# A change to a kernel

A Trainium2 kernel in Tile. Each change is traced through the code before it is run; then its result is given, and at the end why.

## The inputs

From the reference program:

~~~python
D_MODEL = 1024
BATCH = 1
SEQ = 512
DEPTH = 1
DILATED_GROUPS = ((128, 1), (512, 4), (2048, 16))
N_ATT_GROUPS = 3
ATT_HEADS_PER_GROUP = 4
ATT_HEAD_DIM = 128
ATT_WIDTH = N_ATT_GROUPS * ATT_HEADS_PER_GROUP * ATT_HEAD_DIM
ATT_OUT_WIDTH = ATT_HEADS_PER_GROUP * ATT_HEAD_DIM
ATT_Q_BLOCK = 128
ROPE_THETA = 500000.0
ROPE_DIMS = ATT_HEAD_DIM // 4
MLSTM_HEADS = 4
MLSTM_WIDTH = D_MODEL
MLSTM_HEAD_DIM = MLSTM_WIDTH // MLSTM_HEADS
MLSTM_CHUNK = 64
CONV_WIDTH = 4
D_FF = ((8 * D_MODEL // 3 + 127) // 128) * 128
RMS_EPS = 1e-6
COL_SIZES = (ATT_WIDTH, ATT_WIDTH, ATT_WIDTH, 2 * MLSTM_WIDTH, MLSTM_WIDTH, MLSTM_WIDTH,
             MLSTM_HEADS, MLSTM_HEADS, D_MODEL, D_MODEL)
IN_WIDTH = 3 * ATT_WIDTH + 4 * MLSTM_WIDTH + 2 * MLSTM_HEADS + 2 * D_MODEL
DEPTH_2 = 2
N_MIXERS = 2
N_HEADS = 16
HEAD_DIM = 64
N_KV_HEADS = 4
GROUP = N_HEADS // N_KV_HEADS
IDX_HEADS = 8
IDX_DIM = 64
TOPK_MAX = 256
Q_BLOCK = 128
ROPE_THETA_2 = 10000.0
CONV_WIDTH_2 = 3
def setup_inputs(seed=0):
    out = dict(first_inputs(seed))
    for name, value in second_inputs(seed + 1).items():
        if name != "x":
            out[name + "_2"] = value
    return out
def setup_inputs(seed=0):
    import zlib
    import numpy as np
    out = dict(_drawn_inputs(seed))
    spreads = {}
    factors = {'conv_b': 8.0,
     'mlstm_i_bias': 64.0,
     'ffn2_post_g': 3.201,
     'norm1_g_2': 6.359,
     'norm2_g_2': 8.0,
     'attn_q_norm_g_2': 8.0,
     'attn_k_norm_g_2': 8.0,
     'idx_k_ln_g_2': 8.0,
     'idx_k_ln_b_2': 8.0}
    for name, (base, spread) in spreads.items():
        noise = np.random.default_rng([zlib.crc32(name.encode()), seed]).standard_normal(out[name].shape)
        drawn = base * np.exp(spread * noise) if base else spread * noise
        out[name] = __import__('jax').numpy.asarray(drawn.astype(out[name].dtype))
    for name, factor in factors.items():
        out[name] = (out[name] * factor).astype(out[name].dtype)
    return out
~~~

## The kernel

This version passes the check below. Parts that the changes do not touch are left out, as marked.

~~~python
import math
from contextlib import ExitStack
import numpy as np
import concourse.bass as bass
import concourse.tile as tile
from concourse import mybir
from concourse._compat import with_exitstack
F32 = mybir.dt.float32
F32R = mybir.dt.float32r
BF = mybir.dt.bfloat16
I32 = mybir.dt.int32
AF = mybir.ActivationFunctionType
ALU = mybir.AluOpType
AX = mybir.AxisListType
P = 128
S = 512
D = 1024
ND = D // P
NT = S // P
DFF = 2816
EPS = 1e-6
NEG = -1e30
STAGES = ("ffn1", "mix", "ffn2", "dsa", "ffn3", "conv", "ffn4")
MIX_COLS = {}
# ... lines 25 to 29 left out
DSA_COLS = {"q": 0, "k": 1024, "v": 1280, "qi": 1536, "ki": 2048, "wi": 2112}
C_ID, C_INV, C_PERM, C_ZSEL, C_EXP, C_MASK, C_ROPC, C_ROPS, C_END = (
    0, 128, 130, 258, 458, 714, 1866, 2378, 2890)
C_KEEP = C_PERM
# ... lines 34 to 60 left out
class Weights:
    NRAW, NHL = 3, 4
    def __init__(self, nc, raw_pool, hl_pool, plan):
        self.nc, self.rp, self.hp = nc, raw_pool, hl_pool
        self.units = []
        self.chunks = []
        for key, src, kt, cols, subs in plan:
            self.chunks.append((src, kt, cols, len(self.units) + len(subs)))
            for s in subs:
                self.units.append((key, len(self.chunks) - 1, s))
        self.raw = {}
        self.parts = {}
        self.n_load = self.n_split = self.n_take = self.n_done = 0
        self.pool_lo = False
    def _load(self):
        src, kt, cols, _ = self.chunks[self.n_load]
        t = self.rp.tile([P, kt, cols], F32, tag="raw", name=f"raw{self.n_load}")
        self.nc.sync.dma_start(t, src)
        self.raw[self.n_load] = t
        self.n_load += 1
    def _loads(self):
        whole = 0
        if self.n_split < len(self.units):
            whole = self.units[self.n_split][1]
        else:
            whole = len(self.chunks)
        while self.n_load < min(len(self.chunks), whole + self.NRAW):
            self._load()
    def pump(self, most=None):
# ... lines 90 to 93 left out
        while self.n_split < limit:
# ... lines 95 to 98 left out
            hi = self.hp.tile(shape, F32R, tag="whi", name=f"whi{self.n_split}")
            lo = self.hp.tile(shape, F32R, tag="wlo", name=f"wlo{self.n_split}")
# ... lines 101 to 106 left out
    def take(self, key):
        if self.n_split <= self.n_take:
            self.pump()
        assert self.units[self.n_take][0] == key, (self.units[self.n_take][0], key)
        got = self.parts.pop(self.n_take)
        self.n_take += 1
        return got
    def done(self, n=1):
        self.n_done += n
        self.pump()
def chunk_T(key, w, k0, kt, c0, cols):
    src = w[k0 * P:(k0 + kt) * P, c0:c0 + cols].rearrange("(k p) c -> p k c", p=P)
    subs = [(0, kt, c, min(c + P, cols)) for c in range(0, cols, P)]
    return (key, src, kt, cols, subs)
def chunk_N(key, w, k0, kt, c0, cols):
    src = w[k0 * P:(k0 + kt) * P, c0:c0 + cols].rearrange("(k p) c -> p k c", p=P)
    subs = [(k, k + 2, 0, cols) for k in range(0, kt, 2)]
    return (key, src, kt, cols, subs)
HALVES = ((0, 12), (12, 10))
def plan_ffn(n, wg, wu, wd):
    plan = []
    for t0, nt in HALVES:
        for c in range(t0, t0 + nt, 2):
            plan.append(chunk_T(n, wg, 0, ND, c * P, 256))
            plan.append(chunk_T(n, wu, 0, ND, c * P, 256))
        for c in range(0, D, 256):
            plan.append(chunk_T(n, wd, t0, nt // 2, c, 256))
            plan.append(chunk_T(n, wd, t0 + nt // 2, nt // 2, c, 256))
    return plan
def plan_mix(A):
    w = A["w_in"][0]
    C = MIX_COLS
    plan = []
    for g in range(3):
        plan += [chunk_N("mix", w, k, 4, C["v"] + 512 * g, 512) for k in (0, 4)]
    for hh in range(4):
        for n in ("q", "k"):
            plan += [chunk_T("mix", w, 0, ND, C[n] + 512 * g + P * hh, P) for g in range(3)]
    def qk(n):
        return [chunk_T("mix", w, 0, ND, C["qk"] + o + 256 * n, 256) for o in (0, 1024)]
    plan += [chunk_T("mix", w, 0, ND, C["ga"] + 256 * n, 256) for n in range(4)]
    plan += qk(0)
    for g in range(2):
        plan += [chunk_N("mix", w, k, 4, C["vm"] + 512 * g, 512) for k in (0, 4)]
    for n in range(1, 4):
        plan += qk(n)
    plan += [chunk_T("mix", A["w_att_branch"][0], 0, 4, P * d, 256) for d in range(0, ND, 2)]
    for n in range(4):
        plan.append(chunk_T("mix", w, 0, ND, C["om"] + 256 * n, 256))
    for d in range(0, ND, 2):
        plan.append(chunk_T("mix", w, 0, ND, C["gm"] + P * d, 256))
        plan.append(chunk_T("mix", A["w_mlstm_branch"][0], 0, ND, P * d, 256))
    for d in range(0, ND, 2):
        plan.append(chunk_T("mix", A["w_out"][0], 0, ND, P * d, 256))
    return plan
def plan_dsa(A):
    w = A["attn_w_in_2"][0]
    C = DSA_COLS
    plan = [chunk_T("dsa", w, 0, ND, C["qi"] + 256 * c, 256) for c in range(2)]
    plan.append(chunk_T("dsa", w, 0, ND, C["ki"], 72))
    plan += [chunk_T("dsa", w, 0, ND, C["k"], 256), chunk_T("dsa", w, 0, ND, C["v"], 256)]
    plan += [chunk_T("dsa", w, 0, ND, C["q"] + 256 * c, 256) for c in range(4)]
    plan += [chunk_T("dsa", A["attn_w_out_2"][0], 0, ND, 256 * c, 256) for c in range(4)]
    return plan
def plan_conv(A):
    w = A["conv_w_in_2"][0]
    plan = []
    for d in range(0, ND, 2):
        for n in (1, 2, 0):
            plan.append(chunk_T("conv", w, 0, ND, D * n + P * d, 256))
    plan += [chunk_T("conv", A["conv_w_out_2"][0], 0, ND, 256 * c, 256) for c in range(4)]
    return plan
@with_exitstack
def body(ctx: ExitStack, tc: tile.TileContext, A: dict, consts: bass.AP, out: bass.AP,
# ... lines 181 to 184 left out
    cp = ctx.enter_context(tc.tile_pool(name="cst", bufs=1))
    bp = ctx.enter_context(tc.tile_pool(name="big", bufs=1))
    rawp = ctx.enter_context(tc.tile_pool(name="raw", bufs=Weights.NRAW))
    hlp = ctx.enter_context(tc.tile_pool(name="hl", bufs=Weights.NHL))
    tp = ctx.enter_context(tc.tile_pool(name="tmp", bufs=4))
    sp = ctx.enter_context(tc.tile_pool(name="side", bufs=2))
    sp1 = ctx.enter_context(tc.tile_pool(name="side1", bufs=2))
    cl = ctx.enter_context(tc.tile_pool(name="col", bufs=8))
    pmm = ctx.enter_context(tc.tile_pool(name="pmm", bufs=4, space=bass.MemoryType.PSUM))
    pbg = ctx.enter_context(tc.tile_pool(name="pbg", bufs=1, space=bass.MemoryType.PSUM))
    uniq = [0]
    def nm(s):
        uniq[0] += 1
        return f"{s}_{uniq[0]}"
    def big(tag, dt=F32, shape=(P, S)):
        return bp.tile(list(shape), dt, tag=tag, name=nm(tag))
    def tmp(shape=(P, S), dt=F32):
        return tp.tile(list(shape), dt, tag="t", name=nm("t"))
    def side(tag, shape, dt=F32):
        return sp.tile(list(shape), dt, tag=tag, name=nm(tag))
    def colt(shape=(P, 4)):
        return cl.tile(list(shape), F32, tag="col", name=nm("col"))
    def pm():
        return pmm.tile([P, S], F32, tag="mm", name=nm("mm"))
    def pb(tag):
        return pbg.tile([P, 1024], F32, tag=tag, name=nm(tag))
    plan = []
# ... lines 212 to 225 left out
    W = Weights(nc, rawp, hlp, plan)
# ... lines 227 to 231 left out
    cst = cp.tile([P, C_KEEP], F32, tag="cst", name="cst")
    nc.scalar.dma_start(cst, consts[:, 0:C_KEEP])
    ident = cst[:, C_ID:C_ID + P]
    masks = cp.tile([P, 1152], BF, tag="masks", name="masks")
    nc.gpsimd.dma_start(masks, consts[:, C_MASK:C_MASK + 1152])
    dram = ctx.enter_context(tc.tile_pool(name="dram", bufs=1, space=bass.MemoryType.DRAM))
    inv_col, sgn_col = cst[:, C_INV:C_INV + 1], cst[:, C_INV + 1:C_INV + 2]
    W.pump()
    ones = cp.tile([P, P], F32, tag="ones", name="ones")
    nc.vector.memset(ones, 1.0)
    mhalf = cp.tile([P, 4], F32, tag="mhalf", name="mhalf")
    nc.vector.memset(mhalf, -0.5)
    rowsA = tmp((P, P))
    at = 0
# ... lines 246 to 263 left out
    gb = cp.tile([P, 1], F32, tag="gb", name="gb")
# ... lines 265 to 267 left out
    cA = cp.tile([P, P], F32, tag="cA", name="cA")
    cB = cp.tile([P, P], F32, tag="cB", name="cB")
    for rows, cols in ((rowsA, cA), (rowsB, cB)):
        ps = pm()
        nc.tensor.transpose(ps[:, :P], rows, ident)
        nc.vector.tensor_copy(cols, ps[:, :P])
    def gcol(n, d, n_cols=1):
        c = colA[n] + d
        return cA[:, c:c + n_cols]
    half_post = {}
    for n in ("ffn1_post_g", "ffn2_post_g"):
        half_post[n] = cp.tile([P, ND], F32, tag="h" + n, name="h" + n)
        nc.vector.tensor_scalar(half_post[n], gcol(n, 0, ND), 0.5, None, op0=ALU.mult)
    X = [big(f"X{d}") for d in range(ND)]
    table = [None]
    def act(o, i, f, **kw):
        want = "nle" if f in (AF.Exp, AF.Ln) else "silu" if f == AF.Silu else "sig" if f == AF.Sigmoid else "sin" if f == AF.Sin else None
        if want is not None and want != table[0]:
            if want == "nle":
                nc.scalar.preload_act_table_set("natural_log_exp_and_others")
            table[0] = want
        nc.scalar.activation(o, i, f, **kw)
    csilu = cp.tile([P, ND], F32, tag="csilu", name="csilu")
    act(csilu, cB[:, 64:72], AF.Silu)
    class Sums:
        def __init__(self, tag):
            self.tag = tag
            self.n = 0
        def add(self, t, final, eng=None):
            if self.n == 0:
                self.acc = side("acc", (P, S))
                nc.scalar.activation(self.acc, t, AF.Square)
            else:
                sq = side("sq", (P, S))
                nc.scalar.activation(sq, t, AF.Square)
                if final:
                    self.sq = sq
                else:
                    (eng or nc.vector).tensor_tensor(self.acc, self.acc, sq, op=ALU.add)
            self.n += 1
        def columns(self):
            ps = self.ps = pb("A")
            for i, t in enumerate((self.acc, self.sq)):
                for j in range(NT):
                    nc.tensor.matmul(ps[:, P * j:P * (j + 1)], t[:, P * j:P * (j + 1)], ones,
                                     start=(i == 0 and j == 0), stop=(i == 1), skip_group_check=True)
            v, y, z = colt(), colt(), colt()
            nc.vector.tensor_scalar(v, ps[:, 0:S:P], 1.0 / D, EPS, op0=ALU.mult, op1=ALU.add)
# ... lines 316 to 320 left out
        def spread(self):
            ps = self.ps
            for j in range(NT):
                nc.tensor.matmul(ps[:, S + P * j:S + P * (j + 1)], self.r[:, j:j + 1].to_broadcast([P, P]),
                                 ident, start=True, stop=True)
            return ps[:, S:2 * S]
        def rstd(self):
            self.columns()
            return self.spread()
    def mm3(ps, whi, wlo, hhi, hlo, start, stop):
        nc.tensor.matmul(ps, whi, hhi, start=start, stop=False)
        nc.tensor.matmul(ps, whi, hlo, start=False, stop=False)
        nc.tensor.matmul(ps, wlo, hhi, start=False, stop=stop)
    side_work = []
    slow_work = []
    deferred = []
    def step():
        todo, deferred[:] = deferred[:], []
        for f in todo:
            f()
        if side_work:
            try:
                next(side_work[0])
            except StopIteration:
                side_work.pop(0)
    n_slow = [0]
    def slow_step():
        n_slow[0] += 1
        for _ in range(2 if n_slow[0] % 6 == 0 else 1):
            if slow_work and not side_work:
                try:
                    next(slow_work[0])
                except StopIteration:
                    slow_work.pop(0)
    def finish_side():
        while side_work or deferred:
            step()
    def one_T(key, rhs, m=P):
        hi, lo = W.take(key)
        ps = pm()
        n = len(rhs)
        for k in range(n):
            mm3(ps[:m], hi[:, k, :], lo[:, k, :], rhs[k][0], rhs[k][1], k == 0, k == n - 1)
        return ps
    def proj_T(key, n, rhs, evac, group=0, m=P, late=None, got=None):
        K = len(rhs)
        if group:
            parts = [W.take(key) for _ in range(group)]
            pss = [pm() for _ in range(group)]
            cut = K - 3
            for k in range(cut):
                for (hi, lo), ps in zip(parts, pss):
                    mm3(ps, hi[:, k, :], lo[:, k, :], rhs[k][0], rhs[k][1], k == 0, False)
            for c, ((hi, lo), ps) in enumerate(zip(parts, pss)):
                for k in range(cut, K):
                    mm3(ps, hi[:, k, :], lo[:, k, :], rhs[k][0], rhs[k][1], False, k == K - 1)
                if late is None:
                    evac(c, ps)
                else:
                    if c == 0:
                        late.columns()
                    if c == group - 2:
                        got(late.spread())
                        for b in range(c):
                            evac(b, pss[b])
                    if c >= group - 2:
                        evac(c, ps)
                W.done()
        for c in range(group, n):
            ps = one_T(key, rhs, m)
            step()
            evac(c, ps)
            W.done()
            slow_step()
    def proj_N(key, kt, lhs, evac, mids=()):
        pss = [pm() for _ in range(NT)]
        for k0 in range(0, kt, 2):
            hi, lo = W.take(key)
            order = [(k, j) for k in range(k0, k0 + 2) for j in range(NT)]
            if k0 + 2 == kt:
                order = [(k, j) for j in range(NT) for k in range(k0, k0 + 2)]
            for k, j in order:
                ahi, alo = lhs(k, j)
                s, e = k == 0, k == kt - 1
                nc.tensor.matmul(pss[j], ahi, hi[:, k - k0, :], start=s, stop=False)
                nc.tensor.matmul(pss[j], ahi, lo[:, k - k0, :], start=False, stop=False)
                nc.tensor.matmul(pss[j], alo, hi[:, k - k0, :], start=False, stop=e)
                if e and j < len(mids) and mids[j]:
# ... lines 409 to 414 left out
        W.done()
    def split(hi, lo, src):
        nc.scalar.copy(hi, src)
        nc.vector.tensor_tensor(lo, src, hi.bitcast(F32), op=ALU.subtract)
    def h_tiles():
        return [(big(f"H{d}", F32R), big(f"L{d}", F32R)) for d in range(ND)]
    xs = [None]
    def x_done(d):
        if d == 0:
            xs[0] = Sums("x")
        xs[0].add(X[d], d == ND - 1, nc.gpsimd if d < 5 else nc.vector)
    def gain_only(n):
        H = h_tiles()
        def make(d):
            hi, lo = H[d]
            g = gcol(n, d)
            nc.scalar.activation(hi, X[d], AF.Copy, scale=g)
            nc.vector.scalar_tensor_tensor(lo, X[d], g, hi.bitcast(F32), op0=ALU.mult, op1=ALU.subtract)
        return H, make
    def to_sbuf(ps, tag):
        t = big(tag)
        nc.scalar.copy(t, ps)
        return t
    def normed(gains, shift=None):
        H = h_tiles()
        R = xs[0].rstd()
# ... lines 441 to 456 left out
    def ffn(key, H, late, down):
        R = None
        def got(ps):
            nonlocal R
            R = to_sbuf(ps, "R")
# ... lines 462 to 464 left out
            def evac(c, ps):
                q, up, i = c // 4, (c % 4) // 2, c % 2
                if not up:
                    s = tmp()
                    if late is not None:
                        nc.vector.tensor_tensor(s, ps, R, op=ALU.mult)
                        act(s, s, AF.Silu)
                    else:
                        act(s, ps, AF.Silu)
                    sil[2 * q + i] = s
                else:
                    s = sil.pop(2 * q + i)
                    nc.vector.tensor_tensor(s, s, ps, op=ALU.mult)
                    if late is not None:
                        nc.gpsimd.tensor_tensor(s, s, R, op=ALU.mult)
                    split(*acts[2 * q + i], s)
# ... lines 481 to 495 left out
    def post_norm(F, sums, gains, make=None):
        R = sums.rstd()
        Rs = to_sbuf(R, "R")
        for d in range(ND):
            if d % 2:
                nc.gpsimd.tensor_tensor(F[d], F[d], Rs, op=ALU.mult)
            else:
                nc.vector.tensor_tensor(F[d], F[d], R, op=ALU.mult)
            nc.vector.scalar_tensor_tensor(X[d], F[d], gains(d), X[d], op0=ALU.mult, op1=ALU.add)
            if make:
                make(d)
            x_done(d)
    def ffn_block1(n, H, following):
        F = [None] * ND
        sums = Sums("f")
        def down(half, d, ps):
            if half == 0:
                F[d] = big(f"F{d}")
                nc.scalar.copy(F[d], ps)
            else:
                nc.vector.tensor_tensor(F[d], F[d], ps, op=ALU.add)
                sums.add(F[d], d == ND - 1, nc.gpsimd if d < 5 else nc.vector)
# ... lines 518 to 520 left out
        H, make = gain_only(following) if following else (None, None)
# ... lines 522 to 524 left out
    arow = cp.tile([P, P], F32, tag="arow", name="arow")
    modc = cp.tile([P, 96], F32, tag="modc", name="modc")
    gsc = cp.tile([P, 4, ND], F32, tag="gsc", name="gsc")
    def modulation(layers=(0, 1)):
        todo = [(layer, cg, k) for layer in layers for cg in range(8) for k in range(ND)]
        loaded = {}
        def load(i):
            if i < len(todo):
                layer, cg, k = todo[i]
                loaded[i] = side("ada_w", (P, 768))
                nc.gpsimd.dma_start(loaded[i], A["ada_w_2"][layer, k * P:(k + 1) * P, 768 * cg:768 * (cg + 1)])
        waiting = []
        def reduce(layer, cg, acc):
            ps = pb("A")
            nc.tensor.matmul(ps[0:1, 0:512], ones[:, 0:1], acc[:, 0:512], start=True, stop=True)
            nc.tensor.matmul(ps[0:1, 512:768], ones[:, 0:1], acc[:, 512:768], start=True, stop=True)
            for h in range(2):
                row = side("sq", (P, S))
                nc.scalar.copy(row[0:1, 0:384], ps[0:1, 384 * h:384 * (h + 1)])
                r0 = 48 * layer + 6 * cg + 3 * h
                nc.sync.dma_start(arow[r0:r0 + 3, :], row[0:1, 0:384])
        load(0)
        for i, (layer, cg, k) in enumerate(todo):
            load(i + 1)
            w = loaded.pop(i)
            if k == 0:
                acc = sp1.tile([P, 768], F32, tag="wide", name=nm("wide"))
# ... lines 552 to 554 left out
            if k == 1 and waiting:
                reduce(*waiting.pop())
            if k == ND - 1:
                waiting.append((layer, cg, acc))
            yield
        while waiting:
            reduce(*waiting.pop())
    def modulation_end():
        br = tmp((96, P))
        nc.sync.dma_start(br, A["ada_b_2"].rearrange("l (r p) -> (l r) p", p=P))
        nc.vector.tensor_tensor(br, arow[0:96], br, op=ALU.add)
        ps = pm()
        nc.tensor.transpose(ps[:, 0:96], br, ident[0:96, 0:96])
        nc.vector.tensor_copy(modc, ps[:, 0:96])
        for layer in range(2):
            for i, n in enumerate(("norm1_g_2", "norm2_g_2")):
                sc = modc[:, 48 * layer + 24 * i + 8:48 * layer + 24 * i + 16]
                nc.vector.scalar_tensor_tensor(gsc[:, 2 * layer + i, :], sc, 1.0,
                                               gcol(n, ND * layer, ND), op0=ALU.add, op1=ALU.mult)
    def mod(layer, what, d):
        c = 48 * layer + 8 * what + d
        return modc[:, c:c + 1]
    def ada_norm(layer, i):
        return normed(lambda d: gsc[:, 2 * layer + i, d:d + 1], lambda d: mod(layer, 3 * i, d))
    def gated(layer, i):
        def add(d, ps):
            nc.vector.scalar_tensor_tensor(X[d], ps, mod(layer, 3 * i + 2, d), X[d], op0=ALU.mult,
                                           op1=ALU.add)
        return add
    final_stage = stages[-1]
    def give(d):
        ps = pb("B")
        for j in range(NT):
            nc.tensor.transpose(ps[:, P * j:P * (j + 1)], X[d][:, P * j:P * (j + 1)], ident)
        o = tmp((P, NT, P))
        nc.scalar.copy(o, ps[:, 0:S])
        nc.sync.dma_start(out[0, :, P * d:P * (d + 1)].rearrange("(j p) c -> p j c", p=P), o)
    def ffn_block2(key, layer, is_last):
        H = ada_norm(layer, 1)
        add = gated(layer, 1)
        def down(half, d, ps):
            add(d, ps)
            if half:
                if is_last:
                    give(d)
                else:
                    x_done(d)
        ffn(key, H, None, down)
    def conv_block(layer):
        H = ada_norm(layer, 0)
        add = gated(layer, 0)
        Z = [(big(f"U{2 * i}", F32R), big(f"U{2 * i + 1}", F32R)) for i in range(ND)]
        hold = {}
        def evac(c, ps):
            dp, what, i = c // 6, (c % 6) // 2, c % 2
            d = 2 * dp + i
            if what == 0:
                hold[i] = tmp()
                nc.scalar.copy(hold[i], ps)
            elif what == 1:
                t = hold[i]
                nc.vector.tensor_tensor(t, t, ps, op=ALU.mult)
                y = tmp()
                c0 = colA["conv_w_2"]
                w = [cA[:, c0 + ND * j + d:c0 + ND * j + d + 1] for j in range(3)]
                nc.scalar.activation(y, t, AF.Copy, scale=w[2])
                nc.vector.scalar_tensor_tensor(y[:, 1:], t[:, :S - 1], w[1], y[:, 1:], op0=ALU.mult, op1=ALU.add)
                nc.vector.scalar_tensor_tensor(y[:, 2:], t[:, :S - 2], w[0], y[:, 2:], op0=ALU.mult, op1=ALU.add)
                hold[i] = y
            else:
                y = hold.pop(i)
                nc.vector.tensor_tensor(y, y, ps, op=ALU.mult)
                split(*Z[d], y)
        proj_T("conv", 24, H, evac, group=4)
        def evac_out(d, ps):
            add(d, ps)
            x_done(d)
        proj_T("conv", ND, Z, evac_out)
    def rstd_wide(out, v, t, scale, bias):
        act(t, v, AF.Ln, scale=scale, bias=bias)
        act(out, t, AF.Exp, scale=-0.5)
    def mixer(H, following):
        xsum = xs[0]
        keep = dram.tile([ND, P, S], F32, name="keep_x")
# ... lines 639 to 643 left out
        acol = cp.tile([P, NT, 4], F32, tag="acol", name="acol")
        gates_out = {}
        def gate_rows():
# ... lines 647 to 669 left out
            M = t2[0:4]
# ... lines 671 to 684 left out
        rcol = cp.tile([P, 2, 4], F32, tag="rcol", name="rcol")
        def norms():
            norm["R"] = R = to_sbuf(xsum.spread(), "R")
            nc.vector.tensor_copy(rcol[:, 0], xsum.r)
            ps = pb("B")
            for r in range(4):
                nc.tensor.transpose(ps[:, P * r:P * (r + 1)], R[:, r:S:4], ident)
            nc.vector.tensor_copy(rcol[:, 1], ps[:, 0:S:P])
# ... lines 693 to 698 left out
        R = norm["R"]
# ... lines 700 to 706 left out
        ps = pm()
# ... lines 708 to 713 left out
        QK = {}
        def att_heads(hh):
# ... lines 716 to 735 left out
            def transposed(pr):
                ps = pb("B")
                for b in range(6):
                    nc.tensor.transpose(ps[:, P * b:P * (b + 1)], pr[:, P * b:P * (b + 1)], ident)
                pt = sp1.tile([P, 768], F32, tag="wide", name=nm("wide"))
                nc.scalar.copy(pt, ps[:, 0:768])
                return ps[:, 768:896], pt
            def values(r, ps, pt):
                vs = [va[0, x] for x in range(4)] + [va[1, r], va[2, r]]
                for b, v in enumerate(vs):
                    nc.tensor.matmul(ps, v[:, vc], pt[:, P * b:P * (b + 1)], start=(b == 0), stop=(b == 5))
                hi, lo = att[hh]
                nc.scalar.copy(hi[:, r:S:4], ps)
                nc.vector.tensor_tensor(lo[:, r:S:4], ps, hi.bitcast(F32)[:, r:S:4], op=ALU.subtract)
# ... lines 750 to 762 left out
            def evac(c, ps, hh=hh):
                t = QK[hh][c]
                nc.vector.tensor_tensor(t.rearrange("p (r n) -> p n r", r=4), ps.rearrange("p (n r) -> p n r", r=4),
                                        R.rearrange("p (n r) -> p n r", r=4), op=ALU.mult)
                x1 = t[0:32]
                t1, t2 = side("acc", (P, S)), side("sq", (P, S))
                nc.vector.stream_shuffle(t2[0:32], x1, [(i + 16) % 32 for i in range(32)])
                nc.gpsimd.tensor_tensor(t1[0:32], x1, ropc[0:32], op=ALU.mult)
                nc.gpsimd.tensor_tensor(t2[0:32], t2[0:32], rops[0:32], op=ALU.mult)
                nc.vector.tensor_tensor(x1, t1[0:32], t2[0:32], op=ALU.add)
# ... lines 773 to 776 left out
        def evac_ga(d, ps):
            part[d] = big(f"X{d}")
            nc.vector.tensor_tensor(part[d], ps, R, op=ALU.mult)
        proj_T("mix", ND, H, evac_ga)
        def att_gates():
            for d in range(ND):
                act(part[d], part[d], AF.Sigmoid)
                if d % 4 == 3:
                    yield
        side_work.append(att_gates())
        qk = {}
        def qk_tile(n, i, is_k):
            o = 4 * n + i + 2 * is_k
            return big(f"U{o}" if o < 12 else f"U{o + 8}")
        def evac_qk(n):
            def evac(c, ps):
                is_k, i = c // 2, c % 2
                t = 8 * is_k + 2 * n + i
                x, y = tmp(), qk_tile(n, i, is_k)
                w = [cB[:, 16 * j + t:16 * j + t + 1] for j in range(4)]
                b = gcol("conv_b", t)
                nc.vector.tensor_tensor(x, ps, R, op=ALU.mult)
                nc.scalar.activation(y, x, AF.Identity, scale=w[3], bias=b)
                for sh in (1, 2, 3):
                    nc.vector.scalar_tensor_tensor(y[:, sh:], x[:, :S - sh], w[3 - sh], y[:, sh:],
                                                   op0=ALU.mult, op1=ALU.add)
                qk[n, is_k, i] = y
# ... lines 804 to 831 left out
            def score(ps, o, j):
                for i in range(2):
                    nc.tensor.matmul(ps[:, o:o + S - P * j], k[i][:, P * j:P * (j + 1)], q[i][:, P * j:],
                                     start=(i == 0), stop=(i == 1))
            def weigh(t, ps):
                nc.vector.scalar_tensor_tensor(t, ps, 1.0 / 16.0, t, op0=ALU.mult, op1=ALU.mult)
# ... lines 838 to 894 left out
        def sig(c, ps):
            s = gated_by[c] = tmp()
            nc.vector.tensor_tensor(s, ps, R, op=ALU.mult)
            act(s, s, AF.Sigmoid)
        proj_T("mix", ND, att, lambda d, ps: nc.vector.tensor_tensor(part[d], part[d], ps, op=ALU.mult))
        finish_side()
        ML = [None] * ND
        def evac_o(d, ps):
            n, i = d // 2, d % 2
            s = tmp()
            nc.vector.tensor_tensor(s, ps, R, op=ALU.mult)
            act(s, s, AF.Sigmoid)
            nc.vector.tensor_tensor(s, s, ml_raw[n][i], op=ALU.mult)
            tags = [(0, 1), (1, 1)] if i == 0 else [(0, 0), (1, 0)]
            def tag(j, is_k):
                o = 4 * n + j + 2 * is_k
                return f"U{o}" if o < 12 else f"U{o + 8}"
            ML[d] = (big(tag(*tags[0]), F32R), big(tag(*tags[1]), F32R))
            split(*ML[d], s)
# ... lines 914 to 917 left out
            def evac_ml(c, ps):
                d = dp + c
                s = gated_by.pop(c)
                nc.vector.tensor_tensor(s, s, ps, op=ALU.mult)
                e = nc.vector if d >= ND - 2 else nc.gpsimd
                e.tensor_tensor(part[d], part[d], s, op=ALU.add)
# ... lines 924 to 929 left out
        F = [None] * ND
        sums = Sums("y")
        def evac_out(d, ps):
            F[d] = big(f"F{d}")
            nc.scalar.copy(F[d], ps)
            sums.add(F[d], d == ND - 1, nc.gpsimd if d < 5 else nc.vector)
        proj_T("mix", ND, merged, evac_out, group=4)
        H, make = gain_only(following) if following else (None, None)
# ... lines 938 to 940 left out
    def angles():
# ... lines 942 to 954 left out
        for o, turn, add in ((cos, 0.25, math.pi / 2), (sin, 0.0, 0.0)):
# ... lines 956 to 968 left out
        trig["cos"], trig["sin"] = cos, sin
    def newton(y, v, scale, t):
        nc.vector.tensor_tensor(t, y, y, op=ALU.mult)
        nc.vector.scalar_tensor_tensor(t, v, -0.5 * scale, t, op0=ALU.mult, op1=ALU.mult)
        nc.vector.scalar_tensor_tensor(y, t, 1.5, y, op0=ALU.add, op1=ALU.mult)
    def dsa_block(layer):
        some = sp1.tile([P, 768], F32, tag="wide", name="dsa_consts")
        nc.scalar.dma_start(some[:, 0:C_MASK - C_ZSEL], consts[:, C_ZSEL:C_MASK])
        H = ada_norm(layer, 0)
        cos, sin = trig["cos"], trig["sin"]
        W.pool_lo = True
        wscale = 8.0 ** -0.5 * 64.0 ** -0.5
        def rope(raw, n=P, then=None):
            t = tmp()[0:n]
            for a in range(0, n, 64):
                nc.sync.dma_start(t[a:a + 32], raw[a + 32:a + 64])
                nc.sync.dma_start(t[a + 32:a + 64], raw[a:a + 32])
            nc.gpsimd.tensor_tensor(raw, raw, cos[0:n], op=ALU.mult)
            def rest():
                nc.gpsimd.tensor_tensor(t, t, sin[0:n], op=ALU.mult)
                nc.vector.tensor_tensor(raw, raw, t, op=ALU.add)
                if then:
                    deferred.append(then)
            deferred.append(rest)
        QI = [big(f"U{i}") for i in range(4)]
        kiA, kiB = big("U4"), big("U5")
        KZ = [(big(f"U{6 + 2 * g}"), big(f"U{7 + 2 * g}")) for g in range(4)]
        for a, b in [(kiA, kiB)] + KZ:
            nc.gpsimd.memset(a[64:128], 0.0)
            nc.gpsimd.memset(b[0:64], 0.0)
        def evac_qi(c, ps):
            nc.scalar.copy(QI[c], ps)
            rope(QI[c])
        proj_T("dsa", 4, H, evac_qi, group=4)
        wcol = cp.tile([P, P], F32, tag="arow", name="wcol")[:, 0:8 * NT].rearrange("p (j h) -> p j h", h=8)
        def evac_ki(c, ps):
            raw = big("F4")
            nc.scalar.copy(raw[0:72], ps[0:72])
            x = raw[0:64]
            def rest():
                pw = pm()
                for j in range(NT):
                    nc.tensor.transpose(pw[:, 72 * j:72 * (j + 1)], raw[0:72, P * j:P * (j + 1)], ident[0:72, 0:72])
                p1 = pm()
                nc.tensor.matmul(p1[0:64], ones[0:64, 0:64], x, start=True, stop=True)
                nc.vector.scalar_tensor_tensor(x, p1[0:64], -1.0 / 64, x, op0=ALU.mult, op1=ALU.add)
                nc.vector.tensor_scalar(wcol, pw[:, 0:288].rearrange("p (j c) -> p j c", c=72)[:, :, 64:72],
                                        wscale, None, op0=ALU.mult)
                v, y = side("sq", (P, S))[0:64], side("sq", (P, S))[0:64]
                nc.scalar.activation(v, x, AF.Square)
                def more():
                    p2 = pm()
                    nc.tensor.matmul(p2[0:64], ones[0:64, 0:64], v, start=True, stop=True)
                    nc.vector.tensor_scalar(v, p2[0:64], 1.0 / 64, EPS, op0=ALU.mult, op1=ALU.add)
                    act(y, v, AF.Ln)
                    act(y, y, AF.Exp, scale=-0.5)
                    newton(y, v, 1.0, side("acc", (P, S))[0:64])
                    nc.vector.tensor_tensor(x, x, y, op=ALU.mult)
                    nc.vector.tensor_scalar(x, x, cB[0:64, 74:75], cB[0:64, 75:76], op0=ALU.mult, op1=ALU.add)
                    def last():
                        nc.scalar.copy(kiA[0:64], x)
                        nc.scalar.copy(kiB[64:128], x)
                    rope(x, 64, last)
                deferred.append(more)
            deferred.append(rest)
        proj_T("dsa", 1, H, evac_ki, m=72)
        sel = [None] * NT
        sel_t = big("U22", BF, (P, 2, S))
        sel_u = big("U23", BF, (P, 2, S))
        sel[0] = masks[:, 896:1024]
        TAKEN = -3e38
        def select(j):
            n = P * (j + 1)
            sc = big(f"F{j}")
            for h in range(0, 8, 2):
                ps = pb("A")
                for i in range(2):
                    nc.tensor.matmul(ps[:, S * i:S * i + n], QI[h // 2][:, P * j:P * (j + 1)],
                                     (kiA, kiB)[i][:, 0:n], start=True, stop=True)
                for i in range(2):
                    w = wcol[:, j, h + i:h + i + 1]
                    t = side("sq", (P, S))
                    nc.scalar.activation(t[:, 0:n], ps[:, S * i:S * i + n], AF.Relu)
                    if h + i == 0:
                        nc.vector.tensor_scalar(sc[:, 0:n], t[:, 0:n], w, None, op0=ALU.mult)
                    else:
                        nc.vector.scalar_tensor_tensor(sc[:, 0:n], t[:, 0:n], w, sc[:, 0:n], op0=ALU.mult,
                                                       op1=ALU.add)
                if h % 4 == 2:
                    yield
            dg = sc[:, P * j:n]
            nc.gpsimd.affine_select(dg, dg, pattern=[[-1, P]], base=0, channel_multiplier=1,
                                    compare_op=ALU.is_ge, fill=NEG)
            for i in range(16):
                m8 = colt((P, 8))
                nc.vector.max(m8, sc[:, 0:n])
                nc.vector.match_replace(sc[:, 0:n], m8, sc[:, 0:n], TAKEN)
                if i % (6 - j) == 5 - j:
                    yield
            sel[j] = sel_t[:, j - 1] if j < 3 else sel_u[:, 0]
            nc.vector.tensor_scalar(sel[j][:, 0:n], sc[:, 0:n], -2e38, NEG, op0=ALU.is_gt, op1=ALU.mult)
        ss = pb("B")
        zsel = some[:, 0:200].rearrange("p (t h) -> p t h", h=20)
        kexp = [some[0:4, C_EXP - C_ZSEL + P * t:C_EXP - C_ZSEL + P * (t + 1)] for t in range(2)]
        def squares(t, ps, start, stop):
            sq = side("acc", (P, S))
            nc.scalar.activation(sq, ps, AF.Square)
            deferred.append(lambda: nc.tensor.matmul(ss[0:20, 0:S] if t >= 2 else ss[0:20, S:2 * S], zsel[:, t, :],
                                                     sq, start=start, stop=stop))
        kraw = [big("F5"), big("F0")]
        def evac_k(c, ps):
            nc.scalar.activation(kraw[c], ps, AF.Copy, scale=cB[:, 73:74])
            squares(c, ps, c == 0, c == 1)
            if c == 0:
                return
            def rest():
                v, y = tmp()[0:4], tmp()[0:4]
                nc.vector.tensor_scalar(v, ss[0:4, S:2 * S], 1.0 / 64, EPS, op0=ALU.mult, op1=ALU.add)
                act(y, v, AF.Ln)
                act(y, y, AF.Exp, scale=-0.5)
                newton(y, v, 1.0, tmp()[0:4])
                def more():
                    for t in range(2):
                        p1 = pm()
                        nc.tensor.matmul(p1, kexp[t], y, start=True, stop=True)
                        o = kraw[t]
                        nc.vector.tensor_tensor(o, o, p1, op=ALU.mult)
                        def last(t=t, o=o):
                            for i, (a, b) in ((0, KZ[2 * t]), (1, KZ[2 * t + 1])):
                                nc.scalar.copy(a[0:64], o[64 * i:64 * i + 64])
                                nc.scalar.copy(b[64:128], o[64 * i:64 * i + 64])
                        rope(o, then=last)
                deferred.append(more)
            deferred.append(rest)
        proj_T("dsa", 2, H, evac_k)
        V = [big("F6"), big("F7")]
        def evac_v(c, ps):
            raw = tmp()
            nc.scalar.copy(raw, ps)
            def rest():
                pt = pm()
                for j in range(NT):
                    nc.tensor.transpose(pt[:, P * j:P * (j + 1)], raw[:, P * j:P * (j + 1)], ident)
                for jj in range(2):
                    nc.scalar.copy(V[jj].rearrange("p (j c) -> p j c", j=2)[:, :, P * c:P * (c + 1)],
                                   pt[:, 256 * jj:256 * (jj + 1)].rearrange("p (j c) -> p j c", j=2))
            deferred.append(rest)
        proj_T("dsa", 2, H, evac_v)
        for j in (1, 2, 3):
            side_work.append(select(j))
        Q = [big(f"U{14 + i}") for i in range(8)]
        def evac_q(c, ps):
            nc.scalar.activation(Q[c], ps, AF.Copy, scale=cB[:, 72:73])
            squares(2 + c, ps, c == 0, c == 7)
            rope(Q[c])
        proj_T("dsa", 8, H, evac_q)
        step()
        step()
        rows = tmp()
        nc.scalar.copy(rows[0:20], ss[0:20, 0:S])
        ps = pm()
        for j in range(NT):
            nc.tensor.transpose(ps[:, 20 * j:20 * (j + 1)], rows[0:20, P * j:P * (j + 1)], ident[0:20, 0:20])
        v, rq, t = tmp(), big("R", F32, (P, 80)), tmp()
        nc.vector.tensor_scalar(v[:, 0:80], ps[:, 0:80], 1.0 / 64, EPS, op0=ALU.mult, op1=ALU.add)
        act(t[:, 0:80], v[:, 0:80], AF.Ln)
        act(rq, t[:, 0:80], AF.Exp, scale=-0.5)
        newton(rq, v[:, 0:80], 1.0, t[:, 0:80])
        nc.vector.tensor_scalar(rq, rq, -(64.0 ** -0.5), None, op0=ALU.mult)
        O = [(big(f"H{i}", F32R), big(f"L{i}", F32R)) for i in range(8)]
        units = [(j, hp) for j in range(NT) for hp in range(8)]
        probs, trans = {}, {}
        def scores(u):
# ... lines 1142 to 1144 left out
            for i in range(2):
                ps = pm()
                nc.tensor.matmul(ps[:, 0:n], Q[hp][:, P * j:n], KZ[hp // 2][i][:, 0:n], start=True, stop=True)
                pss.append(ps)
            prs = []
            for i in range(2):
                pr = side(("acc", "sq")[i], (P, S))[:, 0:n]
                m, l = colt((P, 1)), colt((P, 1))
                c = 20 * j + 4 + 2 * hp + i
                nc.vector.tensor_tensor_reduce(pr, pss[i][:, 0:n], sel[j][:, 0:n], rq[:, c:c + 1], 3e38, ALU.add,
                                               ALU.min, m)
                act(pr, pr, AF.Exp, scale=-1.0, bias=m, accum_out=l)
                nc.vector.reciprocal(l, l)
                nc.gpsimd.tensor_scalar(pr, pr, l, 0.0, op0=ALU.mult, op1=ALU.add)
                prs.append(pr)
            probs[u] = prs
        def transposed(u):
            j, hp = units[u]
            n = P * (j + 1)
            ps = pb("AB"[u % 2])
            trans[u] = []
            for i, pr in enumerate(probs.pop(u)):
                for b in range(j + 1):
                    nc.tensor.transpose(ps[:, S * i + P * b:S * i + P * (b + 1)], pr[:, P * b:P * (b + 1)], ident)
                pt = side("ada_w", (P, 768)) if i else sp1.tile([P, 768], F32, tag="wide", name=nm("wide"))
                nc.scalar.copy(pt[:, 0:n], ps[:, S * i:S * i + n])
                trans[u].append(pt)
        def values(u):
            j, hp = units[u]
            pts = trans.pop(u)
            ob = pm()
            kv = hp // 2
            for b in range(j + 1):
# ... lines 1178 to 1184 left out
        for u in range(len(units) + 2):
            if u < len(units):
                while sel[units[u][0]] is None:
                    step()
                scores(u)
            if 0 <= u - 2:
                values(u - 2)
            if 0 <= u - 1 < len(units):
                transposed(u - 1)
            step()
        W.pool_lo = False
        add = gated(layer, 0)
        def evac_out(d, ps):
            add(d, ps)
            x_done(d)
        proj_T("dsa", ND, O, evac_out, group=4)
    pre = {"ffn1": "ffn1_pre_g", "mix": "mix_pre_g", "ffn2": "ffn2_pre_g"}
    H, make = gain_only(pre[stages[0]]) if stages[0] in pre else (None, None)
    for d in range(ND):
        ps = pm()
        for j in range(NT):
            nc.tensor.transpose(ps[:, P * j:P * (j + 1)], xn[j, d // 4][:, P * (d % 4):P * (d % 4 + 1)], ident)
# ... lines 1207 to 1210 left out
    mod_layers = [0, 1] if any(s in stages for s in STAGES[3:]) else []
    if "ffn1" not in stages:
        for _ in modulation(mod_layers):
            pass
    for n, st in enumerate(stages):
        following = pre.get(stages[n + 1]) if n + 1 < len(stages) else None
        if st in ("ffn1", "ffn2"):
            if mod_layers and "ffn1" in stages:
                if st == "ffn2" and "dsa" in stages:
                    slow_work.append(angles())
                slow_work.append(modulation([mod_layers.pop(0)]))
            H = ffn_block1(st, H, following)
        elif st == "mix":
            H = mixer(H, following)
        elif st == "dsa":
            if "ffn1" not in stages:
                modulation_end()
# ... lines 1228 to 1247 left out
_INS = ['x', 'ffn1_pre_g', 'ffn1_w_gate', 'ffn1_w_up', 'ffn1_w_down', 'ffn1_post_g', 'mix_pre_g',
# ... lines 1249 to 1254 left out
def build(inputs, first=0, last=len(STAGES)):
    import concourse.bacc as bacc
    nc = bacc.Bacc("TRN2", target_bir_lowering=False, num_devices=1)
    arrays, A = {}, {}
    for name in _INS:
        a = np.ascontiguousarray(inputs[name])
        arrays[f"in_{name}_dram"] = a
        A[name] = nc.dram_tensor(f"in_{name}_dram", a.shape, mybir.dt.from_np(a.dtype), kind="ExternalInput").ap()
    arrays["consts_dram"] = shape_constants()
    consts = nc.dram_tensor("consts_dram", arrays["consts_dram"].shape, F32, kind="ExternalInput").ap()
    out = nc.dram_tensor("out_0_dram", (1, S, D), F32, kind="ExternalOutput").ap()
    with tile.TileContext(nc) as tc:
        body(tc, A, consts, out, first, last)
    return nc, arrays
def kernel(**inputs):
    from concourse.bass_utils import run_bass_kernel_spmd
    nc, arrays = build(inputs)
    r = run_bass_kernel_spmd(nc, [arrays], core_ids=[0])
    return r.results[0]["out_0_dram"]
~~~

## The check

Each version is built for the chip and then run in the instruction-level simulator with its race detector on. The run must end, and the outputs must be finite and agree with the reference within bounds. A version can fail by a data race, a semaphore race, a deadlock, NaN or inf, wrong values, a read of memory that it has not written, or a refusal by the build. The simulator fills memory that was never written with NaN and refuses most reads of bytes that still belong to an earlier tile. Tile gives a tile its slot at its first write; tiles of one tag take their slots in the order in which the code first writes them, while other ready work may be reordered; a deadlock over slots is found when the kernel is built.

## Change 1, to the kernel above

~~~diff
--- before.py
+++ after.py
@@ -162,10 +162,11 @@
 def plan_dsa(A):
     w = A["attn_w_in_2"][0]
     C = DSA_COLS
-    plan = [chunk_T("dsa", w, 0, ND, C["qi"] + 256 * c, 256) for c in range(2)]
-    plan.append(chunk_T("dsa", w, 0, ND, C["ki"], 72))
-    plan += [chunk_T("dsa", w, 0, ND, C["k"], 256), chunk_T("dsa", w, 0, ND, C["v"], 256)]
+    plan = [chunk_T("dsa", w, 0, ND, C["ki"], 72)]
+    plan += [chunk_T("dsa", w, 0, ND, C["qi"] + 256 * c, 256) for c in range(2)]
+    plan.append(chunk_T("dsa", w, 0, ND, C["k"], 256))
     plan += [chunk_T("dsa", w, 0, ND, C["q"] + 256 * c, 256) for c in range(4)]
+    plan.append(chunk_T("dsa", w, 0, ND, C["v"], 256))
     plan += [chunk_T("dsa", A["attn_w_out_2"][0], 0, ND, 256 * c, 256) for c in range(4)]
     return plan
 def plan_conv(A):
@@ -334,15 +335,17 @@
     side_work = []
     slow_work = []
     deferred = []
+    pace = [1]
     def step():
         todo, deferred[:] = deferred[:], []
         for f in todo:
             f()
-        if side_work:
-            try:
-                next(side_work[0])
-            except StopIteration:
-                side_work.pop(0)
+        for _ in range(pace[0]):
+            if side_work:
+                try:
+                    next(side_work[0])
+                except StopIteration:
+                    side_work.pop(0)
     n_slow = [0]
     def slow_step():
         n_slow[0] += 1
@@ -370,10 +373,11 @@
             cut = K - 3
             for k in range(cut):
                 for (hi, lo), ps in zip(parts, pss):
-                    mm3(ps, hi[:, k, :], lo[:, k, :], rhs[k][0], rhs[k][1], k == 0, False)
+                    mm3(ps[:hi.shape[2]], hi[:, k, :], lo[:, k, :], rhs[k][0], rhs[k][1], k == 0, False)
             for c, ((hi, lo), ps) in enumerate(zip(parts, pss)):
                 for k in range(cut, K):
-                    mm3(ps, hi[:, k, :], lo[:, k, :], rhs[k][0], rhs[k][1], False, k == K - 1)
+                    mm3(ps[:hi.shape[2]], hi[:, k, :], lo[:, k, :], rhs[k][0], rhs[k][1], False, k == K - 1)
+                step()
                 if late is None:
                     evac(c, ps)
                 else:
@@ -999,17 +1003,17 @@
         def evac_qi(c, ps):
             nc.scalar.copy(QI[c], ps)
             rope(QI[c])
-        proj_T("dsa", 4, H, evac_qi, group=4)
+        ready = []
         wcol = cp.tile([P, P], F32, tag="arow", name="wcol")[:, 0:8 * NT].rearrange("p (j h) -> p j h", h=8)
         def evac_ki(c, ps):
             raw = big("F4")
             nc.scalar.copy(raw[0:72], ps[0:72])
             x = raw[0:64]
             def rest():
-                pw = pm()
+                both = pb("A")
+                pw, p1 = both[:, 0:S], both[:, S:2 * S]
                 for j in range(NT):
                     nc.tensor.transpose(pw[:, 72 * j:72 * (j + 1)], raw[0:72, P * j:P * (j + 1)], ident[0:72, 0:72])
-                p1 = pm()
                 nc.tensor.matmul(p1[0:64], ones[0:64, 0:64], x, start=True, stop=True)
                 nc.vector.scalar_tensor_tensor(x, p1[0:64], -1.0 / 64, x, op0=ALU.mult, op1=ALU.add)
                 nc.vector.tensor_scalar(wcol, pw[:, 0:288].rearrange("p (j c) -> p j c", c=72)[:, :, 64:72],
@@ -1017,7 +1021,7 @@
                 v, y = side("sq", (P, S))[0:64], side("sq", (P, S))[0:64]
                 nc.scalar.activation(v, x, AF.Square)
                 def more():
-                    p2 = pm()
+                    p2 = pb("A")[:, 0:S]
                     nc.tensor.matmul(p2[0:64], ones[0:64, 0:64], v, start=True, stop=True)
                     nc.vector.tensor_scalar(v, p2[0:64], 1.0 / 64, EPS, op0=ALU.mult, op1=ALU.add)
                     act(y, v, AF.Ln)
@@ -1028,16 +1032,19 @@
                     def last():
                         nc.scalar.copy(kiA[0:64], x)
                         nc.scalar.copy(kiB[64:128], x)
+                        ready.append(True)
                     rope(x, 64, last)
                 deferred.append(more)
             deferred.append(rest)
-        proj_T("dsa", 1, H, evac_ki, m=72)
+        proj_T("dsa", 5, H, lambda c, ps: evac_qi(c - 1, ps) if c else evac_ki(c, ps), group=4)
         sel = [None] * NT
         sel_t = big("U22", BF, (P, 2, S))
         sel_u = big("U23", BF, (P, 2, S))
         sel[0] = masks[:, 896:1024]
         TAKEN = -3e38
         def select(j):
+            while not ready:
+                yield
             n = P * (j + 1)
             sc = big(f"F{j}")
             for h in range(0, 8, 2):
@@ -1054,8 +1061,7 @@
                     else:
                         nc.vector.scalar_tensor_tensor(sc[:, 0:n], t[:, 0:n], w, sc[:, 0:n], op0=ALU.mult,
                                                        op1=ALU.add)
-                if h % 4 == 2:
-                    yield
+                yield
             dg = sc[:, P * j:n]
             nc.gpsimd.affine_select(dg, dg, pattern=[[-1, P]], base=0, channel_multiplier=1,
                                     compare_op=ALU.is_ge, fill=NEG)
@@ -1063,8 +1069,7 @@
                 m8 = colt((P, 8))
                 nc.vector.max(m8, sc[:, 0:n])
                 nc.vector.match_replace(sc[:, 0:n], m8, sc[:, 0:n], TAKEN)
-                if i % (6 - j) == 5 - j:
-                    yield
+                yield
             sel[j] = sel_t[:, j - 1] if j < 3 else sel_u[:, 0]
             nc.vector.tensor_scalar(sel[j][:, 0:n], sc[:, 0:n], -2e38, NEG, op0=ALU.is_gt, op1=ALU.mult)
         ss = pb("B")
@@ -1073,8 +1078,10 @@
         def squares(t, ps, start, stop):
             sq = side("acc", (P, S))
             nc.scalar.activation(sq, ps, AF.Square)
-            deferred.append(lambda: nc.tensor.matmul(ss[0:20, 0:S] if t >= 2 else ss[0:20, S:2 * S], zsel[:, t, :],
-                                                     sq, start=start, stop=stop))
+            def add():
+                nc.tensor.matmul(ss[0:20, 0:S] if t >= 2 else ss[0:20, S:2 * S], zsel[:, t, :], sq,
+                                 start=start, stop=stop)
+            deferred.append(lambda: deferred.append(add))
         kraw = [big("F5"), big("F0")]
         def evac_k(c, ps):
             nc.scalar.activation(kraw[c], ps, AF.Copy, scale=cB[:, 73:74])
@@ -1082,7 +1089,7 @@
             if c == 0:
                 return
             def rest():
-                v, y = tmp()[0:4], tmp()[0:4]
+                v, y = tmp()[0:4], sp1.tile([P, 768], F32, tag="wide", name=nm("wide"))[0:4, 0:S]
                 nc.vector.tensor_scalar(v, ss[0:4, S:2 * S], 1.0 / 64, EPS, op0=ALU.mult, op1=ALU.add)
                 act(y, v, AF.Ln)
                 act(y, y, AF.Exp, scale=-0.5)
@@ -1099,8 +1106,16 @@
                                 nc.scalar.copy(b[64:128], o[64 * i:64 * i + 64])
                         rope(o, then=last)
                 deferred.append(more)
-            deferred.append(rest)
+            deferred.append(lambda: deferred.append(lambda: deferred.append(rest)))
+        for j in (1, 2, 3):
+            side_work.append(select(j))
+        pace[0] = 4
         proj_T("dsa", 2, H, evac_k)
+        Q = [big(f"U{14 + i}") for i in range(8)]
+        def evac_q(c, ps):
+            nc.scalar.activation(Q[c], ps, AF.Copy, scale=cB[:, 72:73])
+            squares(2 + c, ps, c == 0, c == 7)
+            rope(Q[c])
         V = [big("F6"), big("F7")]
         def evac_v(c, ps):
             raw = tmp()
@@ -1113,17 +1128,8 @@
                     nc.scalar.copy(V[jj].rearrange("p (j c) -> p j c", j=2)[:, :, P * c:P * (c + 1)],
                                    pt[:, 256 * jj:256 * (jj + 1)].rearrange("p (j c) -> p j c", j=2))
             deferred.append(rest)
+        proj_T("dsa", 8, H, evac_q)
         proj_T("dsa", 2, H, evac_v)
-        for j in (1, 2, 3):
-            side_work.append(select(j))
-        Q = [big(f"U{14 + i}") for i in range(8)]
-        def evac_q(c, ps):
-            nc.scalar.activation(Q[c], ps, AF.Copy, scale=cB[:, 72:73])
-            squares(2 + c, ps, c == 0, c == 7)
-            rope(Q[c])
-        proj_T("dsa", 8, H, evac_q)
-        step()
-        step()
         rows = tmp()
         nc.scalar.copy(rows[0:20], ss[0:20, 0:S])
         ps = pm()
@@ -1135,6 +1141,7 @@
         act(rq, t[:, 0:80], AF.Exp, scale=-0.5)
         newton(rq, v[:, 0:80], 1.0, t[:, 0:80])
         nc.vector.tensor_scalar(rq, rq, -(64.0 ** -0.5), None, op0=ALU.mult)
+        pace[0] = 1
         O = [(big(f"H{i}", F32R), big(f"L{i}", F32R)) for i in range(8)]
         units = [(j, hp) for j in range(NT) for hp in range(8)]
         probs, trans = {}, {}
@@ -1193,6 +1200,7 @@
                 transposed(u - 1)
             step()
         W.pool_lo = False
+        finish_side()
         add = gated(layer, 0)
         def evac_out(d, ps):
             add(d, ps)
~~~

### Trace

1. The hunks in order.
 - `plan_dsa`: weight order becomes ki, qi×2, k, q×4, v, out.
 - `step`: advances the side generator `pace[0]` times.
 - `proj_T` group path: output sliced to `ps[:hi.shape[2]]`, and a `step()` added before each evacuation.
 - `evac_ki`: `pw`, `p1`, `p2` move from `pm()` to tag "A", and `ready` is appended in `last`.
 - ki and qi become one `proj_T` of 5 with group=4.
 - `select`: waits on `ready` and yields more often.
 - `squares`: the `ss` matmul is deferred one step longer.
 - k norm: `y` moves to tag "wide", and `rest` is deferred two steps longer.
 - `select` is queued before k, with pace 4 until after the q norm.
 - q runs before v, the two bare `step()` calls go, and `finish_side()` precedes the output projection.

2. Weight order. Are units taken in the planned order? Calls take 5 units (ki, qi0..3), 2 (k), 8 (q), 2 (v), then 8 (out). The plan has ki (72 columns, one unit), qi 2×2, k 2, q 4×2, v 2, out 4×2. All keys are "dsa", so the `take` assertion would not notice a swap, but the sequences agree. The group takes 4 units and `NHL` is 4, as other groups do. The body of `pump` is left out.

3. Shapes in the group. Unit 0 is `hi` of [P, 8, 72], so `mm3` writes `ps[:72]`. `evac_ki` reads only `ps[0:72]`. Units 1 to 3 have 128 columns. Unit 4 goes through `one_T` with m=128, which suits qi3. The old m=72 is no longer needed.

4. Group `step()` and PSUM. `pmm` has 4 slots and the group holds all 4. Would deferred work need a fifth?
 - c=0: nothing printed in this block has been deferred yet.
 - c=1: the ki `rest` runs and uses `pb("A")`: `pw` in bank one (288 columns), `p1` in bank two. No `pm()`.
 - c=2: `more` runs with a new `pb("A")`. All readers of `both` were issued in `rest`.
 - c=3: the rope rest of x runs, along with r1.

 That closes for this call. The other printed group calls are conv, the mixer output and the DSA output. The mixer output follows a `finish_side()` with no visible append after it, and the DSA output has the new `finish_side()`. In conv the queues hold nothing visible. Lines of `ffn` and `att_heads` are left out, and no fault can be rested on them.

5. Is ki ready before `select` uses it? c=1 runs `rest`; c=2 runs `more`, which calls `rope(x, 64, last)`; c=3 runs its rest, appending `last`; c=4 runs `last`, which writes `kiA[0:64]` and `kiB[64:128]`. The other halves came from the gpsimd memsets. `ready` is therefore set before k begins. qi3's rope rest is appended at c=4 and runs in the k c=0 step, where `todo` runs before `next(side_work[0])`. So `QI[3]` is final in program order before h=6 reads it.

6. `squares` and the two "acc" slots. Could a third `sq` be written before the first is consumed?
 - k0 evacuated: its lambda is queued. k c=1 step turns it into `add0`; `sq1` is written.
 - q c=0 step runs `add0`; only then is q0's `sq` written.
 - q c=1 step runs `add1`; then q1's `sq`.
 - Middle, q4: its `add` runs in the q6 step, before q6's evacuation writes the third tile.
 - Last, q7: v c=0 queues its `add`, v c=1 runs it.

 At most two are live at a first write. `select` takes "sq", not "acc". No cycle here.

7. Does the k `rest` read a complete `ss[0:4, S:2*S]`? After evac_k(1), step q0 runs `add0`, step q1 runs `add1` (stop=True), and step q2 runs `rest`. The read follows both. q's `start=True` for t=2 falls in bank one of `ss`, while k's sums lie in bank two. The Trainium skill's PSUM page says the first flag clears bits only in the bank that holds the output, so q cannot destroy k's sum.

8. Does the q read still see all eight sums after the two `step()` calls are removed? `rows` copies `ss[0:20, 0:S]` after v. `addq7` was issued in the v c=1 step, with stop at c == 7. The two v projections supply the two steps that were removed.

9. "wide" has 2 slots. `some` holds one until the last zsel use, `addq7`. `y` takes the other, with its last use in `more`. The next writer is `transposed(0)`, after both. `act(y, v, AF.Ln)` writes `y[0:4, 0:S]` before any read, and the matmul pairs it with `some[0:4]`, both starting at partition 0. Two slots suffice.

10. "t" has 4 slots. In program order: tq0, tq1, then at step q2 `v` and the newton tile; tq2 reuses tq0 (consumed in step q1). Step q3 takes two rope tiles, over `v` and the newton tile, both finished; tq3 takes tq1's slot. At the end: raw0, raw1, rows, v, t. raw0 was finished in the v c=1 step, so `t` has a slot while raw1 waits. The printed part of `scores` takes no "t".

11. V now comes late. Is `V` complete before `values(0)`? v1's `rest` is still pending after `proj_T`. The loop at u=0 does `scores(0)` and then `step()`, which runs it; `values(0)` comes at u=2. Its `pm()` follows two score tiles already read by the reduces. `H` is last read by the v projection, before `O` reuses those tags.

12. `select` pacing. Each generator takes 4+16 yields and one stopping call, 21 in all, 63 for three. Twelve steps at pace 4 give 48: `select(1)` and `select(2)` finish and `select(3)` is 6 calls in. At pace 1 the remaining 15 are over before u=24; the `while sel[...] is None` loop covers any shortfall. Tag "A" meets no other user between ki and `transposed`. Its sc tiles are F1 to F3, distinct from F4, F5, F0, F6 and F7. The "sq" tiles are consumed at once, and beside a pending `pr` one slot remains.

13. K readiness: `more` at q3, rope rests at q4, copies into `KZ` at q5. All precede `scores(0)`. `p1` needs two `pm()` besides the current `ps`, three of 4.

14. Forecast: no fault found. The riskiest new access is the later `ss` accumulation against its two readers, closed by `deferred.append(lambda: deferred.append(lambda: deferred.append(rest)))` for k and by the two v steps for q. The left-out group callers remain a small doubt about `step()` while four PSUM slots are held. The version should pass.

Verdict before the run: it passes the check (chance of passing: 85 in 100).

### Result

The version passed the check.

## Why change 1 passed

A near version deadlocked:

~~~text
DeadlockException: Deadlock detected!
Tile mm_1175_10522 (needed by I-10523, InstMatmult from kernel.py::1017) is waiting for a slot of tag 'mm' of pool 'pmm' (bufs=4); all of that tag's slots are held by mm_1170_10428, mm_1171_10429, mm_1172_10430, mm_1174_10517.
If the tiles on a line above must be live at the same time, raise bufs= for their tag or give some of them another tag.
  line 1279, in kernel: nc, arrays = build(inputs)
  line 1274, in build: with tile.TileContext(nc) as tc:
~~~

From that version to this one:

~~~diff
--- before.py
+++ after.py
@@ -1011,8 +1011,8 @@
             x = raw[0:64]
             def rest():
-                pw = pm()
+                both = pb("A")
+                pw, p1 = both[:, 0:S], both[:, S:2 * S]
                 for j in range(NT):
                     nc.tensor.transpose(pw[:, 72 * j:72 * (j + 1)], raw[0:72, P * j:P * (j + 1)], ident[0:72, 0:72])
-                p1 = pm()
                 nc.tensor.matmul(p1[0:64], ones[0:64, 0:64], x, start=True, stop=True)
                 nc.vector.scalar_tensor_tensor(x, p1[0:64], -1.0 / 64, x, op0=ALU.mult, op1=ALU.add)
@@ -1022,5 +1022,5 @@
                 nc.scalar.activation(v, x, AF.Square)
                 def more():
-                    p2 = pm()
+                    p2 = pb("A")[:, 0:S]
                     nc.tensor.matmul(p2[0:64], ones[0:64, 0:64], v, start=True, stop=True)
                     nc.vector.tensor_scalar(v, p2[0:64], 1.0 / 64, EPS, op0=ALU.mult, op1=ALU.add)
~~~

The tightest place is the group of four. `pss = [pm() for _ in range(group)]` takes all four "mm" slots, and the new `step()` runs `rest` at c=1, after ki's tile has been copied out but before `evac(c, ps)` reads the first qi tile.

One slot is then free. In the near version `pw = pm()` takes it and `p1 = pm()` asks for another. The message fits: mm_1175 waits while mm_1170, mm_1171, mm_1172 and mm_1174 hold all four. By the naming order these are likely the three unread qi tiles and `pw`, with mm_1173 missing because `big("F4")` took that number.

In the code, the `wcol` read that ends `pw` follows `p1`'s first reader, and the qi copy follows `step()`. That no release can overtake the wait is shown by the message; the scheduler's reason is not printed.

Here `both = pb("A")` holds `pw` and `p1` as halves of one tile with its own tag, so `rest` needs no "mm" slot. `p2 = pb("A")[:, 0:S]` does the same at c=2; its tile comes after every reader of `both`. The rule, four slots per tag, comes from the code and the message.

The trace in hindsight. The forecast was right. Step 4 decided it: it asked whether deferred work would need a fifth slot while the group holds four, and closed that with "No `pm()`". The near version's message confirms the risk. Step 4 did not spell out that one slot is free at c=1, so it is the second request that would fail.

The 288 columns and the order of `rest`, `more` and `last` over c=1 to c=4 recount correctly.

Step 2 left the body of `pump` open, step 4 the left-out lines of `ffn` and `att_heads`, and step 10 saw only the printed part of `scores`. The simulator pass settles those doubts for this build; a run on a chip is not run.

To carry over. When deferred work is newly run between the evacuations of a group that fills a PSUM tag, count the slots already freed at that point against every tile of the same tag that the deferred code needs at once.
